# Transformer block with attention, spatial gating and product-key expert feed-forward

A Trainium2 kernel in raw Bass, and a series of changes to it. Each change is traced through the code, then its result is given.

The kernel runs one block on 512 tokens with an explicit instruction list for each engine; semaphores carry every order between engines and DMAs. For the first 384 tokens the expert layer is dense: 128 expert tiles pass through a down product, a Gelu, a multiplication by gates and an up product that accumulates in banks 1 to 6. The gates come from one-hot matmuls in 24 turns; ACT copies them into `stage[0]` and `stage[1]` by chunks of 64 tokens and stores them to `gates_dram`, from which SP reloads them for the Vector engine. For the last 128 tokens Pool gathers 256 expert rows for each token into the `rows` slots, and `row_op` consumes them on the Vector engine. The buffers of the last phase lie over memory of earlier phases, so counts such as `stored`, `stored_part`, `act_g` and `dve_row` decide when each may be written.

## The inputs

The reference program's inputs, by name, type and shape:

~~~text
x: float32 [1, 512, 1024]
c: float32 [1, 1024]
w_ada: float32 [1, 1024, 6144]
b_ada: float32 [1, 6144]
g_pre_mix: float32 [1, 1024]
g_post_mix: float32 [1, 1024]
g_pre_ffn: float32 [1, 1024]
g_post_ffn: float32 [1, 1024]
w_in: float32 [1, 1024, 1792]
attn_sinks: float32 [1, 8]
sgu_norm: float32 [1, 512]
sgu_w: float32 [1, 4, 128, 128]
sgu_b: float32 [1, 4, 128]
w_out: float32 [1, 1024, 1024]
peer_query: float32 [1, 1024, 2048]
peer_keys: float32 [1, 8, 2, 128, 128]
peer_down: float32 [1, 16384, 1024]
peer_up: float32 [1, 16384, 1024]
~~~

## The kernel

This version passes the check below. Parts that the changes do not touch are left out, as marked.

~~~python
from contextlib import ExitStack
import concourse.bass as bass
from concourse import mybir
F32 = mybir.dt.float32
F32R = mybir.dt.float32r
U32 = mybir.dt.uint32
ALU = mybir.AluOpType
ACT = mybir.ActivationFunctionType
AXX = mybir.AxisListType.X
P = 128
D = 1024
T = 512
KT = D // P
NB = T // P
HEADS, KV_HEADS, HD = 8, 2, 64
CHUNK = 64
ATT = HEADS * HD
KVW = KV_HEADS * HD
SGU = D - ATT
GROUPS = SGU // P
IN_W = ATT + 2 * KVW + 2 * SGU
K_AT, V_AT = ATT, ATT + KVW
U_AT, SV_AT = ATT + 2 * KVW, ATT + 2 * KVW + SGU
PH = 8
TOPK = 16
KEYS = 128
TILES = KEYS
EPS = 1e-6
LOWEST = -3.0e38
ADA_COLUMN_A = [2, 3, 0, 1]
ADA_ROW_1 = [4, 5]
ADA_COLUMN_B = [8, 9, 6, 7]
ADA_ROW_2 = [10, 11]
ADA_ORDER = ADA_COLUMN_A + ADA_ROW_1 + ADA_COLUMN_B + ADA_ROW_2
ADA_SLOTS = 3
SH1, SC1, SH2, SC2 = 0, 8, 24, 32
ROW_C, ROW_B, ROW_G1, ROW_G2, VECS = 0, 8, 56, 64, 72
Z_K, Z_Q, Z_V, Z_VS, Z_SV, Z_U, Z_JOBS = 0, 1, 5, 6, 7, 11, 15
Z_BANKS = [5, 6, 1, 2, 3] + [5, 6] * 5
Z_ADA = {2: 4, 3: 5, 4: 6, 5: 7, 6: 8, 7: 9, 9: 10, 10: 11}
HEAD_STEPS = 3 * 20 + 12
TB = 8
BY_POOL, BY_ACT = 2, 2
GB = NB - 1
TD = GB * P
PICKS = PH * TOPK
# ... lines 47 to 49 left out
SUMS = AT_1 + TOPK - ROWS_4
OUTS = 2 * GB
IN_FRONT, PER_HEAD, AT_PICKS, BETWEEN = 2, 5, 10, 3
TURNS, AFTER = TD // (2 * TB), 6
PICKS_G = IN_FRONT + PER_HEAD * (PH - 1) + AT_PICKS
FIRST_G = PICKS_G + BETWEEN
AFTER_G = FIRST_G + TURNS
EARLY = AFTER_G + AFTER
CHUNK_T = 64
CHUNKS = TD // CHUNK_T
TURNS_C = CHUNK_T // (2 * TB)
SLOTS = 3
assert FIRST_G % 2 == 0 and EARLY % 2 == 0
ROUNDS = (TILES - EARLY) // 2
def rounds_plan():
    steps, late = [], 0
    for r in range(ROUNDS):
        a = EARLY + 2 * r
        quota = EARLY * (r + 1) // (ROUNDS + 1) - late
        for half in range(2):
            steps.append(("D", a + half))
            for _ in range((quota + 1 - half) // 2):
                steps.append(("U", late))
                late += 1
            if r or half:
                steps.append(("U", a + half - 1))
    return steps + [("U", TILES - 1)] + [("U", n) for n in range(late, EARLY)]
PLAN = rounds_plan()
UPS = [n for kind, n in PLAN if kind == "U"]
UP_AT = {n: u for u, n in enumerate(UPS)}
assert sorted(UPS) == list(range(TILES))
AHEAD = 2
ROWS_KEPT, ROWS_HEADS, ROWS_ROUNDS = 4, 3, 2
ROWS = ROWS_KEPT + ROWS_HEADS + ROWS_ROUNDS
DOTS_HEAD, DOTS_PICKS, DOTS_TURNS = 3, 3, 16
FIRST_DOTS = 3
DOTS_ROUTING = DOTS_HEAD * (PH - FIRST_DOTS) + DOTS_PICKS
DOTS_EARLY = DOTS_ROUTING + DOTS_TURNS
assert DOTS_TURNS % ROWS_KEPT == 0
ROW_OPS = 2 * PICKS
def row_slot(n):
    if n < DOTS_ROUTING:
        return n % (ROWS_KEPT + ROWS_HEADS)
    if n < DOTS_EARLY:
        return (n - DOTS_ROUTING) % ROWS_KEPT
    k = (n - DOTS_EARLY) % (ROWS_KEPT + ROWS_ROUNDS)
    return k if k < ROWS_KEPT else k + ROWS_HEADS
def dots_by_turn(t):
    return DOTS_ROUTING + DOTS_TURNS * t // (TURNS - 1)
def row_before(n):
    return next((m for m in range(n - 1, -1, -1) if row_slot(m) == row_slot(n)), None)
def row_use(n):
    return sum(row_slot(m) == row_slot(n) for m in range(n + 1))
FREE_STEPS = 3
ROW_STEPS = len(PLAN) - FREE_STEPS
LAST_DOT = (PICKS - DOTS_EARLY) * ROW_STEPS // (ROW_OPS - DOTS_EARLY)
def rows_by_step(k):
    if k < LAST_DOT:
        return DOTS_EARLY + (PICKS - DOTS_EARLY) * (k + 1) // LAST_DOT
    if k < LAST_DOT + 2:
        return PICKS
    first = LAST_DOT + 2
    return PICKS + PICKS * min(k + 1 - first, ROW_STEPS - first) // (ROW_STEPS - first)
class Chain:
    def __init__(self, eng, sem):
        self.eng, self.sem, self.base, self.n = eng, sem, 0, 0
    def mark(self, ins):
        ins.then_inc(self.sem, 1)
        self.n += 1
    def wait(self, but=0):
        self.eng.wait_ge(self.sem, self.base + self.n - but)
    def link(self, ins):
        self.mark(ins)
        self.wait()
class Region:
    def __init__(self, nc, start, limit):
        self.nc, self.at, self.limit = nc, start, limit
# ... lines 127 to 134 left out
def build_block(nc, x, c, w_ada, b_ada, g_pre_mix, g_post_mix, g_pre_ffn, g_post_ffn, w_in, attn_sinks,
                sgu_norm, sgu_w, sgu_b, w_out, peer_query, peer_keys, peer_down, peer_up, down_t, keys_t, out):
    ctx = ExitStack()
    with ctx:
        def sem(name):
            return ctx.enter_context(nc.semaphore(name))
# ... lines 141 to 174 left out
        HTW = CHUNK + T
# ... lines 176 to 222 left out
        pqT = [r(f"pqT{i}", [T]) for i in range(2)]
        score = [r(f"score{i}", [NB, KEYS]) for i in range(2)]
        hit = [r(f"hit{i}", [NB, TOPK, TOPK]) for i in range(2)]
        rows_heads = [r(f"rows{i}", [D]) for i in range(ROWS_KEPT, ROWS_KEPT + ROWS_HEADS)]
        rows_heads_end = r.at
        r = Region(nc, heads_at, wq_at)
        cand = r("cand", [NB, SUMS])
        top = r("top", [2, NB, TOPK])
        topi = r("topi", [2, NB, TOPK], U32)
        topf = [r(f"topf{i}", [2, NB, TOPK]) for i in range(2)]
        bests = r("bests", [NB, TOPK])
        besti = r("besti", [NB, TOPK], U32)
        pair = r("pair", [2, NB, TOPK], U32)
        pairf = [r(f"pairf{i}", [2, NB, TOPK]) for i in range(2)]
        place = r("place", [NB, TOPK])
        start = r("start", [NB, TOPK])
        best = r("best", [NB, PH, TOPK])
        bsum = r("bsum", [NB, PH])
        pick = r("pick", [3, NB, PH, TOPK])
        picked_at = r.at
        number = r("number", [TOPK])
        r = Region(nc, picked_at + 64, limit)
        dots = r("dots", [PICKS])
# ... lines 246 to 257 left out
        own = [r(f"own{i}", [3, BY_POOL]) for i in range(2)]
        r = Region(nc, heads_at, picked_at)
        up = [Region(nc, rest_at, hT_at)("up0", [D])] + [r(f"up{i}", [D]) for i in range(1, SLOTS)]
        y = r("y", [D])
        r = Region(nc, hot_at, stage_at)
        uhi = [r("uhi0", [D], F32R)]
        ulo = [r("ulo0", [D], F32R)]
        ahi = [r(f"ahi{i}", [TD], F32R) for i in range(SLOTS)]
        alo = [r(f"alo{i}", [TD], F32R) for i in range(SLOTS)]
        r = Region(nc, stage_at, stage_at + KEYS * CHUNK_T * 4)
        uhi += [r(f"uhi{i}", [D], F32R) for i in range(1, SLOTS)]
        ulo += [r(f"ulo{i}", [D], F32R) for i in range(1, SLOTS)]
        gate = [r(f"gate{i}", [TD]) for i in range(SLOTS)]
        gelu = [r(f"gelu{i}", [TD]) for i in range(SLOTS)]
        rows += [r(f"rows{ROWS - 2}", [D])]
        r = Region(nc, stage_at + KEYS * CHUNK_T * 4, stage_at + 2 * KEYS * CHUNK_T * 4)
        rows += [r(f"rows{ROWS - 1}", [D])]
        yn = [r(f"yn{i}", [D]) for i in range(2)]
        junk = r("junk", [D])
        bank = [ctx.enter_context(nc.psum_tensor(f"bank{i}", [P, 512], F32)) for i in range(8)]
        gates_dram = nc.dram_tensor("gates_dram", [TILES, KEYS, TD], F32).ap()
        gel_dram = nc.dram_tensor("gel_dram", [EARLY, P, TD], F32).ap()
        x_v = x[0].rearrange("(b p) d -> b p d", p=P)
        out_v = out[0].rearrange("(b p) d -> b p d", p=P)
        ada_v = w_ada[0].rearrange("(k p) n -> p k n", p=P)
        w_in_v = w_in[0].rearrange("(k p) n -> p k n", p=P)
        w_out_v = w_out[0].rearrange("(k p) n -> p k n", p=P)
        wq_v = peer_query[0].rearrange("(k p) n -> p k n", p=P)
        down_v = down_t
        up_v = peer_up[0].rearrange("(n p) d -> n p d", p=P)
        def row(ap):
            return ap.broadcast_to([P] + list(ap.shape[1:]))
        def one(view, n):
            return view[bass.ds(n, 1)].rearrange("o p m -> (o p) m")
        def one_down(n):
            return down_v[bass.ds(n, 1)].rearrange("o p k e -> (o p) k e")
        rows_in, sgw_in, misc_in, w_out_in = sem("rows_in"), sem("sgw_in"), sem("misc_in"), sem("w_out_in")
        w_qkv_in, w_sv_in, w_u_in = sem("w_qkv_in"), sem("w_sv_in"), sem("w_u_in")
        x_in = [sem(f"x_in{i}") for i in range(NB)]
        ada_in = [sem(f"ada_in{i}") for i in range(ADA_SLOTS)]
        gp_in, keys_in = sem("gp_in"), sem("keys_in")
        wq_in = [sem(f"wq_in{i}") for i in range(2)]
        stored = [sem(f"stored{i}") for i in range(2)]
        down_in = [sem(f"down_in{i}") for i in range(2)]
        gel_out = [sem(f"gel_out{i}") for i in range(2)]
        up_in = [sem(f"up_in{i}") for i in range(SLOTS)]
        gate_in = [sem(f"gate_in{i}") for i in range(SLOTS)]
        gel_in = [sem(f"gel_in{i}") for i in range(SLOTS)]
        row_in = [sem(f"row_in{i}") for i in range(ROWS)]
        stored_part = [sem(f"stored_part{i}") for i in range(2)]
        out_done = sem("out_done")
        ident_ok, zeros_ok = sem("ident_ok"), sem("zeros_ok")
        pe_rows, pe_wT, pe_ada, pe_h1, pe_z = (sem(n) for n in ("pe_rows", "pe_wT", "pe_ada", "pe_h1", "pe_z"))
        pe_s, pe_pt, pe_o, pe_sgu, pe_mix = (sem(n) for n in ("pe_s", "pe_pt", "pe_o", "pe_sgu", "pe_mix"))
        pe_h2, pe_q, pe_sc, pe_pick = (sem(n) for n in ("pe_h2", "pe_q", "pe_sc", "pe_pick"))
        pe_g, pe_d, pe_y, pe_hn = (sem(n) for n in ("pe_g", "pe_d", "pe_y", "pe_hn"))
# ... lines 314 to 340 left out
        def _(sp):
# ... lines 342 to 345 left out
            def load_ada(n):
                q = ADA_ORDER[n]
                if n >= ADA_SLOTS:
                    sp.wait_ge(dve_ada, 2 * (n - ADA_SLOTS + 1))
                sp.dma_start(ada[n % ADA_SLOTS][:], ada_v[:, :, q * 512:q * 512 + 512]).then_inc(ada_in[n % ADA_SLOTS], 16)
# ... lines 351 to 381 left out
            def load_wq(h, s):
                sp.dma_start(wq[s][:], wq_v[:, :, bass.ds(h * 256 + s * P, P)]).then_inc(wq_in[s], 16)
            def load_down(n, s):
                sp.dma_start(down[s][:], one_down(n)).then_inc(down_in[s], 16)
            def store_gel(n, s):
                sp.wait_ge(act_gelu, n + 1)
                sp.dma_start(one(gel_dram, n), gel[s][:]).then_inc(gel_out[s], 16)
            def next_down(n, s):
                sp.wait_ge(dve_dlo, n + 1)
                load_down(n + 2, s)
# ... lines 392 to 395 left out
            def next_wq(h, s):
                sp.wait_ge(act_wq, 2 * h - 1 + s)
                sp.wait_ge(pool_wq, 2 * h - 1 + s)
                load_wq(h, s)
            def early(n):
                next_down(n, n % 2)
                store_gel(n, n % 2)
# ... lines 403 to 406 left out
            for h in range(1, PH):
# ... lines 408 to 413 left out
                    next_wq(h + 1, 1)
                for n in range(a + 2, a + PER_HEAD):
                    early(n)
            for n in range(IN_FRONT + PER_HEAD * (PH - 1), FIRST_G):
                early(n)
            def load_up(u):
                if u >= SLOTS:
                    sp.wait_ge(dve_ulo, u - SLOTS + 1)
                sp.dma_start(up[u % SLOTS][:], one(up_v, UPS[u])).then_inc(up_in[u % SLOTS], 16)
            def load_gate(u):
                if u >= SLOTS:
                    sp.wait_ge(dve_act, u - SLOTS + 1)
                sp.dma_start(gate[u % SLOTS][:], one(gates_dram, UPS[u])).then_inc(gate_in[u % SLOTS], 16)
            def load_gel(u):
                if UPS[u] < EARLY:
                    if u >= SLOTS:
                        sp.wait_ge(dve_alo, u - SLOTS + 1)
                    sp.dma_start(gelu[u % SLOTS][:], one(gel_dram, UPS[u])).then_inc(gel_in[u % SLOTS], 16)
            load_up(0)
            sp.wait_ge(act_pick, 3)
            for u in range(1, SLOTS):
                load_up(u)
            for n in range(FIRST_G, EARLY - 2):
                early(n)
            for s in range(2):
                sp.wait_ge(gel_out[s], 16 * (AFTER_G // 2))
            sp.wait_ge(stored[0], 16 * (CHUNKS // 2))
            for u in range(SLOTS):
                load_gel(u)
            early(EARLY - 2)
            sp.wait_ge(stored[1], 16 * (CHUNKS // 2 - 1))
            sp.wait_ge(stored_part[0], 32)
            for u in range(SLOTS):
                load_gate(u)
            early(EARLY - 1)
            next_down(EARLY, 0)
            def in_part0(n):
                return n < 16 or EARLY <= n < EARLY + 16
            whole_u = next(u for u, n in enumerate(UPS) if not in_part0(n))
            assert all(n < AFTER_G or n >= EARLY for n in UPS[:whole_u])
            u = SLOTS
            for kind, n in PLAN:
                if kind == "D":
                    if n + 3 < TILES:
                        next_down(n + 1, (n + 1) % 2)
                elif u < TILES:
                    if u == whole_u:
                        sp.wait_ge(stored_part[1], 32)
                        for s in range(2):
                            sp.wait_ge(gel_out[s], 16 * (EARLY // 2))
                    load_gate(u)
                    load_gel(u)
                    load_up(u)
                    u += 1
            for n, b in enumerate((GB, 0, 1, 2)):
                sp.wait_ge(dve_out, n + 1)
                sp.dma_start(out_v[b], x1[:, b, :]).then_inc(out_done, 16)
            sp.wait_ge(out_done, 16 * NB)
        @block.gpsimd
        def _(gp):
            gp.memset(ident[:], 0.0).then_inc(pool, 1)
            gp.memset(ones[:], 1.0).then_inc(ident_ok, 1)
            gp.iota(iota[:], pattern=[[1, P]], base=0, channel_multiplier=0,
                    allow_small_or_imprecise_dtypes=True).then_inc(ident_ok, 1)
# ... lines 478 to 485 left out
            gp.memset(wT[CHUNK:P, :, 0:CHUNK], 0.0).then_inc(zeros_ok, 1)
            def split_wq(h, s):
                gp.wait_ge(act_wq, 2 * h + s + 1)
                gp.tensor_tensor(wqlo[s][:], wq[s][:], wqhi[s][:].bitcast(F32), ALU.subtract).then_inc(pool_wq, 1)
            def measure_hits(h):
                gp.wait_ge(dve_pair, h + 1)
                if h:
                    gp.wait_ge(dve_sel, 2 * h)
                for s in range(2):
                    gp.tensor_tensor(hit[s][:], pairf[h % 2][:, s].unsqueeze(3).broadcast_to([P, NB, TOPK, TOPK]),
                                     iota[:, 0:TOPK].unsqueeze(1).unsqueeze(1).broadcast_to([P, NB, TOPK, TOPK]),
                                     ALU.subtract).then_inc(pool_off, 1)
            def weigh_hits(h):
                gp.wait_ge(dve_top, h + 1)
                if h + 2 < PH:
                    split_wq(h + 2, 1)
                for s in range(2):
                    gp.wait_ge(act_hit, 2 * h + s + 1)
                    gp.tensor_tensor(hit[s][:], hit[s][:],
                                     topf[h % 2][:, s].unsqueeze(2).broadcast_to([P, NB, TOPK, TOPK]),
                                     ALU.mult).then_inc(pool_hit, 1)
                if h + 3 < PH:
                    split_wq(h + 3, 0)
            def gather(n):
                before = row_before(n)
                if before is not None:
                    gp.wait_ge(dve_row, before + 1)
                gp.wait_ge(dve_ids, n % PICKS // TOPK + 1)
                table = peer_down if n < PICKS else peer_up
                at = bass.IndirectOffsetOnAxis(ap=ids[:, n % PICKS:n % PICKS + 1], axis=0)
                gp.indirect_dma_start(rows[row_slot(n)][:], None, table[0], at).then_inc(row_in[row_slot(n)], 16)
            for h in range(2):
                for s in range(2):
# ... lines 519 to 521 left out
            def gathers(until):
                nonlocal asked
                for n in range(asked, until):
                    gather(n)
                    asked = n + 1
# ... lines 527 to 534 left out
            def hot_rows(m, u):
# ... lines 536 to 540 left out
                for k in range(BY_POOL):
                    gp.tensor_scalar(gated1[u][:, TB - BY_POOL + k, :], iota[:], own[u][:, 0, k:k + 1], own[u][:, 2, k:k + 1],
                                     ALU.is_equal, ALU.mult).then_inc(pool_hot, 1)
            for t in range(TURNS):
                for u in range(2):
                    hot_rows(2 * t + u, u)
                if t:
                    gathers(dots_by_turn(max(t - 2, 0)) + ROWS_KEPT)
            gathers(DOTS_EARLY + ROWS_KEPT)
            gp.wait_ge(stored[0], 16 * (CHUNKS // 2))
            for n in range(asked, ROW_OPS):
                if n == DOTS_EARLY + ROWS_KEPT + ROWS_ROUNDS - 1:
                    gp.wait_ge(stored[1], 16 * (CHUNKS // 2 - 1))
                    gp.wait_ge(stored_part[0], 32)
                    gp.wait_ge(stored_part[1], 32)
                gather(n)
        @block.scalar
        def _(act):
            act.dma_start(sgw[:], sgu_w[0].rearrange("g i j -> i g j")).then_inc(sgw_in, 16)
            act.wait_ge(rows_in, 64)
            act.activation(vecs[0:KT, :], vecs[0:KT, :], ACT.Silu).then_inc(act_silu, 1)
# ... lines 562 to 572 left out
            def scores_out(b):
                if b >= 2:
                    act.wait_ge(pe_pt, 2 * b - 2)
                for s in range(2):
                    act.wait_ge(pe_s, 2 * b + s + 1)
                    act.activation(s_sb[b % 2][:, 4 * s:4 * s + 4, :].rearrange("p h k -> p (h k)"),
                                   bank[1 + s][:], ACT.Copy).then_inc(act_s, 1)
            def exps(b):
                act.wait_ge(dve_sub, 2 * b + 2)
                flat = s_sb[b % 2][:].rearrange("p h k -> p (h k)")
                act.activation(flat, flat, ACT.Exp).then_inc(act_exp, 1)
                act.activation(asink[b % 2][:], asink[b % 2][:], ACT.Exp).then_inc(act_exp, 1)
            def transposed_out(b):
                if b >= 2:
                    act.wait_ge(pe_o, b - 1)
                for s in range(2):
                    act.wait_ge(pe_pt, 2 * b + s + 1)
                    act.activation(pT[b % 2][:, 4 * s:4 * s + 4, :].rearrange("p h k -> p (h k)"),
                                   bank[3 + s][:], ACT.Copy).then_inc(act_pt, 1)
            def attended_out(b):
                act.wait_ge(pe_o, b + 1)
                act.activation(catT[:, 0:4, b * P:(b + 1) * P],
                               bank[3][:].rearrange("p (h q) -> p h q", h=4), ACT.Copy).then_inc(act_o, 1)
            for m in range(Z_JOBS):
                act.wait_ge(pe_z, m + 1)
                got = bank[Z_BANKS[m]]
                if m == Z_K:
                    act.activation(kT[:, CHUNK:], got[:], ACT.Copy).then_inc(act_z, 1)
                elif m < Z_V:
                    act.activation(qT[:, m - Z_Q, :], got[:], ACT.Copy, scale=HD ** -0.5).then_inc(act_z, 1)
                elif m < Z_SV:
                    dst = v if m == Z_V else vs
                    act.activation(dst[:].rearrange("p b n -> p (b n)"), got[:], ACT.Copy).then_inc(act_z, 1)
                elif m < Z_U:
                    act.activation(sv[:, m - Z_SV, :], got[:], ACT.Gelu, accum_out=svsum[:, m - Z_SV:m - Z_SV + 1]).then_inc(act_z, 1)
                else:
                    act.activation(uT[:, m - Z_U, :], got[:], ACT.Gelu).then_inc(act_z, 1)
                if m == Z_SV:
                    act.wait_ge(dve_ada, 2 * 10)
# ... lines 612 to 642 left out
            def weights_hi(h, halves, first=False):
                for s in halves:
                    act.wait_ge(wq_in[s], 16 * h + 16)
                    if not first:
                        act.wait_ge(pe_q, 2 * h - 1 + s)
                    act.activation(wqhi[s][:], wq[s][:], ACT.Copy).then_inc(act_wq, 1)
# ... lines 649 to 667 left out
            def down_hi(n, s, first=False):
                act.wait_ge(down_in[s], 8 * (n - s) + 16)
                if not first:
                    act.wait_ge(pe_d, n - 1)
                act.activation(dhi[s][:], down[s][:], ACT.Copy).then_inc(act_dhi, 1)
            def early_gelu(n, s, first=False):
                act.wait_ge(pe_d, n + 1)
                if not first:
                    act.wait_ge(gel_out[s], 8 * (n - s))
                act.activation(gel[s][:], bank[7 * s][:, 0:TD], ACT.Gelu).then_inc(act_gelu, 1)
            def early(n, s, first=False):
                early_gelu(n, s, first=first)
                down_hi(n + 2, s)
            def queries_out(h, halves, first=False):
                for s in halves:
                    act.wait_ge(pe_q, 2 * h + s + 1)
                    if not first:
                        act.wait_ge(pe_sc, 2 * h)
                    act.activation(pqT[s][:], bank[1 + s][:], ACT.Copy).then_inc(act_q, 1)
            def scores_of_out(h, halves, first=False):
                for s in halves:
                    act.wait_ge(pe_sc, 2 * h + s + 1)
                    if not first:
                        act.wait_ge(dve_half, h)
                    act.activation(score[s][:].rearrange("p b k -> p (b k)"), bank[3 + s][:],
                                   ACT.Copy).then_inc(act_sc, 1)
            def hits(h):
                for s in range(2):
                    flat = hit[s][:].rearrange("p b i j -> p (b i j)")
                    act.wait_ge(pool_off, 2 * h + s + 1)
                    act.activation(flat, flat, ACT.Abs).then_inc(act_far, 1)
                    act.wait_ge(act_far, 2 * h + s + 1)
                    act.activation(flat, flat, ACT.Relu, bias=ones[:, 0:1], scale=-1.0).then_inc(act_hit, 1)
# ... lines 701 to 734 left out
            for k in range(3):
                act.wait_ge(pe_pick, k + 1)
                act.activation(pickT[:, k, :], bank[4 + k][:, 0:TD], ACT.Copy).then_inc(act_pick, 1)
            act.wait_ge(act_pick, 3)
            def hot_rows(m, u):
                for k in range(TB - BY_ACT, TB):
                    act.activation(onehot2[u][:, k, :], iota[:], ACT.Abs, bias=pickT[:, 1, m * TB + k:m * TB + k + 1],
                                   scale=-1.0).then_inc(act_away, 1)
                act.wait_ge(act_away, BY_ACT * (m + 1))
                own = onehot2[u][:, TB - BY_ACT:, :]
                act.activation(own, own, ACT.Relu, bias=ones[:, 0:1], scale=-1.0).then_inc(act_hot, 1)
            def gates_out(w, i, u):
                for s in range(2):
                    act.wait_ge(pe_g, 4 * (TURNS_C * w + i) + 2 * u + s + 1)
                    act.activation(
                        stage[w % 2][:, :, i * (2 * TB) + u * TB + 4 * s:i * (2 * TB) + u * TB + 4 * s + 4],
                        bank[1 + 2 * u + s][:].rearrange("p (t i) -> p i t", t=4),
                        ACT.Copy).then_inc(act_g, 1)
            def store_chunk(w, keys_1, signal):
                act.dma_start(gates_dram[keys_1, :, w * CHUNK_T:(w + 1) * CHUNK_T].rearrange("i p t -> p i t"),
                              stage[w % 2][:, keys_1, :]).then_inc(signal, 16)
            def store_turns(w):
                act.wait_ge(act_g, (w + 1) * (CHUNK_T // 4))
                if w < CHUNKS - 1:
                    store_chunk(w, slice(0, KEYS), stored[w % 2])
                else:
                    store_chunk(w, slice(0, 16), stored_part[0])
                    store_chunk(w, slice(EARLY, EARLY + 16), stored_part[0])
                    store_chunk(w, slice(16, EARLY), stored_part[1])
                    store_chunk(w, slice(EARLY + 16, KEYS), stored_part[1])
# ... lines 765 to 780 left out
            def parts_hi(u):
                j = u % SLOTS
                act.wait_ge(dve_act, u + 1)
                if u >= SLOTS:
                    act.wait_ge(pe_u, u - SLOTS + 1)
                act.activation(ahi[j][:], gelu[j][:], ACT.Copy).then_inc(act_ahi, 1)
                act.wait_ge(up_in[j], 16 * (u // SLOTS + 1))
                act.activation(uhi[j][:], up[j][:], ACT.Copy).then_inc(act_uhi, 1)
            def fused_gelu(n):
                act.wait_ge(pe_d, n + 1)
                if n < EARLY + 2:
                    act.wait_ge(gel_out[n % 2], 16 * (EARLY // 2))
                else:
                    act.wait_ge(dve_act, UP_AT[n - 2] + 1)
                act.activation(gel[n % 2][:], bank[7 * (n % 2)][:, 0:TD], ACT.Gelu).then_inc(act_gelu, 1)
            for n in range(AFTER_G, EARLY):
                early(n, n % 2)
            act.wait_ge(stored[0], 16 * (CHUNKS // 2))
            for u in range(AHEAD):
                parts_hi(u)
# ... lines 801 to 825 left out
        def _(ve):
            ch = Chain(ve, dve)
            def mean_square(dst, src, width):
                return ve.tensor_scalar(dst, src, 1.0 / width, EPS, ALU.mult, ALU.add)
# ... lines 830 to 851 left out
            ch.link(ve.tensor_copy(wT[0:CHUNK, :, :], got[0:CHUNK]))
            ve.tensor_copy(wT[CHUNK:P, :, CHUNK:P], got[CHUNK:P, :, CHUNK:P]).then_inc(dve_wT, 1)
            multiply_ada(0)
            ve.wait_ge(act_ss, NB)
# ... lines 856 to 858 left out
            for b in range(NB):
                ve.tensor_scalar(xn1[:, b, :], x1[:, b, :], root[:, b:b + 1], None, ALU.mult).then_inc(dve_xn1, 1)
            def add_bias(first):
                ch.mark(ve.tensor_tensor(modc[:, first:first + KT], bank[0][:, first:first + KT],
                                         columns[:, ROW_B + first:ROW_B + first + KT], ALU.add))
            def make_scale(dst, first, row_g):
                return ve.scalar_tensor_tensor(out=dst[:], in0=modc[:, first:first + KT], scalar=1.0,
                                               in1=columns[:, row_g:row_g + KT], op0=ALU.add, op1=ALU.mult)
# ... lines 867 to 874 left out
            for j in range(0, KT, 2):
                ve.wait_ge(pe_h1, j + 1)
                ve.tensor_scalar(hT[:, j, CHUNK:], bank[1 + j % 4][:], scale1[:, j:j + 1],
                                 modc[:, SH1 + j:SH1 + j + 1], ALU.mult, ALU.add).then_inc(dve_h1, 1)
            def gate_half(n, gg, s):
                ve.wait_ge(pe_ada, n + 1)
                half = gg[:, s * 512:s * 512 + 512]
                ve.tensor_tensor(half, bank[7][:], half, ALU.add).then_inc(dve_gg, 1)
# ... lines 883 to 893 left out
            def softmax_back(b):
                s = s_sb[b % 2]
                ve.wait_ge(act_exp, 2 * b + 2)
                ch.link(ve.tensor_reduce(out=asum[:], in_=s[:], axis=AXX, op=ALU.add))
                ch.link(ve.tensor_tensor(asum[:], asum[:], asink[b % 2][:], ALU.add))
                ch.link(ve.reciprocal(asum[:], asum[:]))
                ve.tensor_tensor(s[:], s[:], asum[:].unsqueeze(2).broadcast_to([P, HEADS, P]), ALU.mult).then_inc(dve_p, 1)
            def spatial(g):
                ve.wait_ge(pe_sgu, g + 1)
                dst = catT[:, 4 + g, :]
                ch.link(ve.tensor_tensor(dst.rearrange("p (b i) -> p b i", b=NB),
                                         bank[5 + g % 2][:].rearrange("p (b i) -> p b i", b=NB),
                                         sgub[:, g].unsqueeze(1).broadcast_to([P, NB, P]), ALU.add))
                ve.tensor_tensor(dst, dst, uT[:, g, :], ALU.mult).then_inc(dve_sgu, 1)
            multiply_ada(4)
            multiply_ada(5)
# ... lines 910 to 934 left out
            for b in range(NB):
                ve.scalar_tensor_tensor(out=sv[:, b, :], in0=sv[:, b, :], scalar=root[:, 4 + b:5 + b], in1=sgun[:],
                                        op0=ALU.mult, op1=ALU.mult).then_inc(dve_vn, 1)
            softmax_back(3)
            for g in range(GROUPS):
# ... lines 940 to 944 left out
            for b in range(NB):
# ... lines 946 to 950 left out
                for s in range(2):
                    half = slice(s * 512, s * 512 + 512)
                    ve.scalar_tensor_tensor(out=xn2[:, b, half], in0=bank[1 + 2 * (b % 2) + s][:],
                                            scalar=root[:, 8 + b:9 + b], in1=gg1[:, half],
                                            op0=ALU.mult, op1=ALU.mult).then_inc(dve_mix, 1)
                ve.wait_ge(dve_mix, 2 * b + 2)
                ve.tensor_tensor(x1[:, b, :], x1[:, b, :], xn2[:, b, :], ALU.add).then_inc(dve_x1, 1)
# ... lines 958 to 960 left out
                ch.link(ve.reciprocal(root[:, 12 + b:13 + b], root[:, 12 + b:13 + b]))
                ve.tensor_scalar(xn2[:, b, :], x1[:, b, :], root[:, 12 + b:13 + b], None, ALU.mult).then_inc(dve_xn2, 1)
            add_bias(SC2)
            add_bias(SH2)
            ch.wait()
            ch.link(make_scale(scale2, SC2, ROW_G2))
            for j in range(KT + 1):
                if j < KT:
# ... lines 969 to 972 left out
                    ve.tensor_scalar(htmp[j % 2][:], bank[3 + j % 4][:], scale2[:, j:j + 1],
                                     modc[:, SH2 + j:SH2 + j + 1], ALU.mult, ALU.add).then_inc(dve_htmp, 1)
                if j >= 1:
                    ve.wait_ge(act_h2, j)
                    ve.tensor_tensor(h2lo[:, j - 1, :], htmp[(j - 1) % 2][:], h2hi[:, j - 1, :].bitcast(F32),
                                     ALU.subtract).then_inc(dve_h2, 1)
            def stand_alone():
                ve.nop(nofuse=True)
            def after_the_list(b):
                if b % 2 == 0:
                    ch.wait(but=2)
                    stand_alone()
            def top16(values, found, places, between):
                for half in range(2):
                    k = slice(8 * half, 8 * half + 8)
                    for b in range(NB):
                        if half == 1:
                            after_the_list(b)
                        elif b == 0:
                            stand_alone()
                        ch.mark(ve.max(found(b)[:, k], values(b)))
                    for b in range(NB):
                        after_the_list(b)
                        ch.mark(ve.max_index(places(b)[:, k], found(b)[:, k], values(b)))
                    if half == 0:
                        for b in range(NB):
                            after_the_list(b)
                            ch.mark(ve.match_replace(out=values(b), in_to_replace=found(b)[:, k], in_values=values(b),
                                                     imm_value=LOWEST))
                        between()
            def down_lo(n, s):
                ve.wait_ge(act_dhi, n + 1)
                ve.tensor_tensor(dlo[s][:], down[s][:], dhi[s][:].bitcast(F32), ALU.subtract).then_inc(dve_dlo, 1)
            lows = iter(range(FIRST_G))
            def next_lo():
                n = next(lows)
                down_lo(n, n % 2)
            def row_op(n):
                k = row_slot(n)
                ve.wait_ge(row_in[k], 16 * row_use(n))
                if n < PICKS:
                    ve.scalar_tensor_tensor(out=rows[k][:], in0=rows[k][:], scalar=1.0, in1=h2nat[:], op0=ALU.mult,
                                            op1=ALU.mult, accum_out=dots[:, n:n + 1]).then_inc(dve_row, 1)
                elif n == PICKS:
                    ve.wait_ge(act_g3, 1)
                    ve.tensor_tensor(coef[:], gel3[:], gate3[:], ALU.mult).then_inc(dve_coef, 1)
                    ve.wait_ge(dve_coef, 1)
                    ve.tensor_scalar(y[:], rows[k][:], coef[:, 0:1], None, ALU.mult).then_inc(dve_row, 1)
                else:
                    ve.wait_ge(dve_row, n)
                    ve.scalar_tensor_tensor(out=y[:], in0=rows[k][:], scalar=coef[:, n - PICKS:n - PICKS + 1], in1=y[:],
                                            op0=ALU.mult, op1=ALU.add).then_inc(dve_row, 1)
            def select(h):
                ve.wait_ge(pool_hit, 2 * h + 2)
                for s in range(2):
                    ve.tensor_reduce(out=pick[:, s, :, h, :],
                                     in_=hit[s][:], axis=AXX, op=ALU.add).then_inc(dve_sel, 1)
            def expert_numbers(h):
                ve.wait_ge(dve_sel, 2 * h + 2)
                if h:
                    ve.wait_ge(dve_ids, h)
                ch.link(ve.scalar_tensor_tensor(out=number[:], in0=pick[:, 0, GB, h, :], scalar=float(KEYS),
                                                in1=pick[:, 1, GB, h, :], op0=ALU.mult, op1=ALU.add))
                ve.tensor_copy(ids[:, h * TOPK:(h + 1) * TOPK], number[:]).then_inc(dve_ids, 1)
            def sums(h, between):
                ch.wait()
                for at, a, a_end, wide in ((0, 0, ROWS_16, TOPK), (AT_4, ROWS_16, ROWS_4, 4), (AT_1, ROWS_4, TOPK, 1)):
                    tall = a_end - a
                    last = ve.tensor_tensor(
                        cand[:, :, at:at + tall * wide].rearrange("p b (i j) -> p b i j", i=tall),
                        top[:, 0, :, a:a_end].unsqueeze(3).broadcast_to([P, NB, tall, wide]),
                        top[:, 1, :, 0:wide].unsqueeze(2).broadcast_to([P, NB, tall, wide]), ALU.add)
                    if a_end < TOPK:
                        ch.mark(last)
                last.then_inc(dve_half, 1)
                ch.wait()
                ve.wait_ge(dve_half, h + 1)
                top16(lambda b: cand[:, b], lambda b: bests[:, b, :], lambda b: besti[:, b, :], between)
            def picks_of(h):
                ve.tensor_copy(topf[h % 2][:], topi[:]).then_inc(dve_top, 1)
                ch.wait()
                ch.mark(ve.tensor_copy(best[:, :, h, :], bests[:]))
                ch.mark(ve.tensor_single_scalar(pair[:, 0], besti[:], 4, op=ALU.logical_shift_right))
                ch.mark(ve.tensor_single_scalar(pair[:, 1], besti[:], 2, op=ALU.logical_shift_right))
                ch.mark(ve.tensor_copy(place[:], besti[:]))
                ch.wait()
                ch.link(ve.tensor_copy(pairf[h % 2][:], pair[:]))
                a, b = pairf[h % 2][:, 0], pairf[h % 2][:, 1]
                ch.link(ve.scalar_tensor_tensor(out=a, in0=b, scalar=float(ROWS_16 - AT_4 // 4), in1=a,
                                                op0=ALU.add, op1=ALU.max))
                ch.link(ve.scalar_tensor_tensor(out=a, in0=place[:], scalar=float(ROWS_4 - AT_1), in1=a,
                                                op0=ALU.add, op1=ALU.max))
                ch.link(ve.tensor_scalar(start[:], a, 4.0, float(AT_4 - 4 * ROWS_16), ALU.mult, ALU.add))
                ch.link(ve.scalar_tensor_tensor(out=start[:], in0=a, scalar=float(TOPK), in1=start[:],
                                                op0=ALU.mult, op1=ALU.min))
                ch.link(ve.scalar_tensor_tensor(out=start[:], in0=a, scalar=float(AT_1 - ROWS_4), in1=start[:],
                                                op0=ALU.add, op1=ALU.min))
                ve.tensor_tensor(b, place[:], start[:], ALU.subtract).then_inc(dve_pair, 1)
# ... lines 1071 to 1103 left out
            ve.tensor_tensor(pick[:, 2], best[:], bsum[:].unsqueeze(3).broadcast_to([P, NB, PH, TOPK]),
                             ALU.mult).then_inc(dve_pick, 1)
            next_lo()
            select(PH - 1)
# ... lines 1108 to 1114 left out
            def hot_rows(m, u):
# ... lines 1116 to 1119 left out
                for k in range(TB - BY_POOL):
                    ve.tensor_scalar(gated1[u][:, k, :], iota[:], pickT[:, 0, m * TB + k:m * TB + k + 1],
                                     pickT[:, 2, m * TB + k:m * TB + k + 1], ALU.is_equal, ALU.mult).then_inc(dve_hot, 1)
            for u in range(2):
                hot_rows(u, u)
# ... lines 1125 to 1136 left out
            def activations(u):
                j = u % SLOTS
                got = gelu[j] if UPS[u] < EARLY else gel[UPS[u] % 2]
                if UPS[u] < EARLY:
                    ve.wait_ge(gel_in[j], 16 * sum(UPS[m] < EARLY for m in range(j, u + 1, SLOTS)))
                else:
                    ve.wait_ge(act_gelu, UPS[u] + 1)
                    if u >= SLOTS:
                        ve.wait_ge(dve_alo, u - SLOTS + 1)
                ve.wait_ge(gate_in[j], 16 * (u // SLOTS + 1))
                ve.tensor_tensor(gelu[j][:], got[:], gate[j][:], ALU.mult).then_inc(dve_act, 1)
            def parts_lo(u):
                j = u % SLOTS
                ve.wait_ge(act_ahi, u + 1)
                ve.tensor_tensor(alo[j][:], gelu[j][:], ahi[j][:].bitcast(F32), ALU.subtract).then_inc(dve_alo, 1)
                ve.wait_ge(act_uhi, u + 1)
                ve.tensor_tensor(ulo[j][:], up[j][:], uhi[j][:].bitcast(F32), ALU.subtract).then_inc(dve_ulo, 1)
            for n in range(AFTER_G, EARLY):
                down_lo(n, n % 2)
            for n in range(EARLY, EARLY + 2):
# ... lines 1157 to 1174 left out
            def residual(b, normed):
                ve.tensor_tensor(x1[:, b, :], x1[:, b, :], normed[:], ALU.add).then_inc(dve_out, 1)
# ... lines 1177 to 1199 left out
        def _(pe):
# ... lines 1201 to 1338 left out
            def query_part(s, k):
                pe.matmul(bank[1 + s][:], wqhi[s][:, k, :], h2hi[:, k, :], start=k == 0, stop=False)
                pe.matmul(bank[1 + s][:], wqhi[s][:, k, :], h2lo[:, k, :], start=False, stop=False)
                return pe.matmul(bank[1 + s][:], wqlo[s][:, k, :], h2hi[:, k, :], start=False, stop=k == KT - 1)
# ... lines 1343 to 1418 left out
            def gate_products(m, u, first=False):
                pe.wait_ge(dve_hot, (1 + TB - BY_POOL) * (m + 1))
                for s in range(2):
# ... lines 1422 to 1424 left out
                    if not first:
                        pe.wait_ge(act_g, 2 * m + s - 3)
                    for k in range(4):
                        last = pe.matmul(bank[1 + 2 * u + s][:, k * P:(k + 1) * P], onehot2[u][:, 4 * s + k, :],
                                         gated1[u][:, 4 * s + k, :], start=True, stop=True)
                    last.then_inc(pe_g, 1)
            def gates_turn(t, e, first=False):
                for u in range(2):
                    gate_products(2 * t + u, u, first=first)
                multiply_down(FIRST_G + t, e)
# ... lines 1435 to 1438 left out
            def up_part(j, q, first=False, last=False):
                got = bank[1 + q]
                tokens, half = slice((q // 2) * P, (q // 2 + 1) * P), slice((q % 2) * 512, (q % 2) * 512 + 512)
                pe.matmul(got[:], ahi[j][:, tokens], uhi[j][:, half], start=first, stop=False)
                pe.matmul(got[:], ahi[j][:, tokens], ulo[j][:, half], start=False, stop=False)
                return pe.matmul(got[:], alo[j][:, tokens], uhi[j][:, half], start=False, stop=last)
            def multiply_up(u):
                pe.wait_ge(dve_alo, u + 1)
                pe.wait_ge(dve_ulo, u + 1)
                for q in range(OUTS):
                    done = up_part(u % SLOTS, q, first=u == 0)
                done.then_inc(pe_u, 1)
            def multiply_last_ups():
                last = (TILES - 2, TILES - 1)
                pe.wait_ge(dve_alo, TILES)
                pe.wait_ge(dve_ulo, TILES)
                for b in range(GB):
                    for u in last:
                        for q in (2 * b, 2 * b + 1):
                            done = up_part(u % SLOTS, q, last=u == last[1])
                            if u == last[1]:
                                done.then_inc(pe_y, 1)
            pe.wait_ge(act_g, TD // 4)
            u = 0
            for kind, n in PLAN:
# ... lines 1464 to 1469 left out
_INS = ["x", "c", "w_ada", "b_ada", "g_pre_mix", "g_post_mix", "g_pre_ffn", "g_post_ffn", "w_in", "attn_sinks",
        "sgu_norm", "sgu_w", "sgu_b", "w_out", "peer_query", "peer_keys", "peer_down", "peer_up"]
def kernel(**inputs):
# ... lines 1473 to 1481 left out
    args = [nc.dram_tensor(n, a.shape, mybir.dt.from_np(a.dtype), kind="ExternalInput").ap() for n, a in arrays.items()]
    result = nc.dram_tensor("out_x", arrays["in_x"].shape, F32, kind="ExternalOutput").ap()
# ... lines 1484 to 1487 left out
~~~

## The check

Each version is built for the chip and then run in the instruction-level simulator with its race detector on. The run must end, and the outputs must be finite and agree with the reference within bounds. A version can fail by a data race (a PSUM bank conflict among them), a semaphore race, a deadlock, NaN or inf, wrong values, a read of memory that it has not written, or a refusal by the build. The simulator fills memory that was never written with NaN and refuses most reads of bytes that still belong to an earlier tile.

## Change 1, to the kernel above

~~~diff
--- before.py
+++ after.py
@@ -549,7 +549,7 @@
             gathers(DOTS_EARLY + ROWS_KEPT)
             gp.wait_ge(stored[0], 16 * (CHUNKS // 2))
             for n in range(asked, ROW_OPS):
-                if n == DOTS_EARLY + ROWS_KEPT + ROWS_ROUNDS - 1:
+                if n == DOTS_EARLY + ROWS_KEPT:
                     gp.wait_ge(stored[1], 16 * (CHUNKS // 2 - 1))
                     gp.wait_ge(stored_part[0], 32)
                     gp.wait_ge(stored_part[1], 32)
~~~

The change moves the Pool queue's waits on stored[1], stored_part[0] and stored_part[1] one gather earlier, to the first gather of the last loop. Two things are to be checked: whether the chunk stores behind those waits can finish without the gather now held behind them, and whether asked is at most DOTS_EARLY + ROWS_KEPT when the loop begins, so that the equality is met.

`store_turns` issues the stores behind these waits on the ACT queue: w = 1 and 3 on `stored[1]` (32), and w = 5 as two stores on each `stored_part` (32). The last call needs `act_g` at 96, which is 24 turns of four copies of gate products. Pool issues all 48 `hot_rows` and the gathers up to 37 before the loop. `dots_by_turn(23)` is 18 + 16 = 34, so rows 0 to 33 are due by the end of the turns. Row 38 is due at `rows_by_step(3)` = 39, in the steps of `PLAN`, and PE has waited for `act_g` at 96 before its own steps. The stores do not need gather 38, and no circle forms.

The turns call `gathers` with at most `dots_by_turn(21)` + 4 = 36. `gathers(DOTS_EARLY + ROWS_KEPT)` then ends with n = 37 and leaves `asked` at 38. The loop starts at 38 and meets the equality on its first trip. Gather 38 fills `rows7` over `stage[0]`, gather 39 fills `rows8` over `stage[1]`, and both follow all the stores.

Verdict: it passes the check.

Result: the version passed the check.

## Change 2, on top of change 1

~~~diff
--- before.py
+++ after.py
@@ -78,6 +78,8 @@
 UPS = [n for kind, n in PLAN if kind == "U"]
 UP_AT = {n: u for u, n in enumerate(UPS)}
 assert sorted(UPS) == list(range(TILES))
+GSET = 4
+assert EARLY % GSET == 0 and TILES % GSET == 0 and 2 * GSET <= 16
 AHEAD = 2
 ROWS_KEPT, ROWS_HEADS, ROWS_ROUNDS = 4, 3, 2
 ROWS = ROWS_KEPT + ROWS_HEADS + ROWS_ROUNDS
@@ -264,18 +266,20 @@
         ulo = [r("ulo0", [D], F32R)]
         ahi = [r(f"ahi{i}", [TD], F32R) for i in range(SLOTS)]
         alo = [r(f"alo{i}", [TD], F32R) for i in range(SLOTS)]
+        gelu = [r(f"gelu{i}", [TD]) for i in range(2)]
         r = Region(nc, stage_at, stage_at + KEYS * CHUNK_T * 4)
         uhi += [r(f"uhi{i}", [D], F32R) for i in range(1, SLOTS)]
         ulo += [r(f"ulo{i}", [D], F32R) for i in range(1, SLOTS)]
-        gate = [r(f"gate{i}", [TD]) for i in range(SLOTS)]
-        gelu = [r(f"gelu{i}", [TD]) for i in range(SLOTS)]
-        rows += [r(f"rows{ROWS - 2}", [D])]
+        gelu += [r("gelu2", [TD])]
+        gate = [[r(f"gate{g}_0", [CHUNKS, GSET, CHUNK_T])] for g in range(2)]
         r = Region(nc, stage_at + KEYS * CHUNK_T * 4, stage_at + 2 * KEYS * CHUNK_T * 4)
-        rows += [r(f"rows{ROWS - 1}", [D])]
+        for g in range(2):
+            gate[g].append(r(f"gate{g}_1", [CHUNKS, GSET, CHUNK_T]))
+        rows += [r(f"rows{i}", [D]) for i in range(ROWS_KEPT + ROWS_HEADS, ROWS)]
         yn = [r(f"yn{i}", [D]) for i in range(2)]
         junk = r("junk", [D])
         bank = [ctx.enter_context(nc.psum_tensor(f"bank{i}", [P, 512], F32)) for i in range(8)]
-        gates_dram = nc.dram_tensor("gates_dram", [TILES, KEYS, TD], F32).ap()
+        gates_dram = nc.dram_tensor("gates_dram", [CHUNKS, KEYS, TILES, CHUNK_T], F32).ap()
         gel_dram = nc.dram_tensor("gel_dram", [EARLY, P, TD], F32).ap()
         x_v = x[0].rearrange("(b p) d -> b p d", p=P)
         out_v = out[0].rearrange("(b p) d -> b p d", p=P)
@@ -301,7 +305,7 @@
         down_in = [sem(f"down_in{i}") for i in range(2)]
         gel_out = [sem(f"gel_out{i}") for i in range(2)]
         up_in = [sem(f"up_in{i}") for i in range(SLOTS)]
-        gate_in = [sem(f"gate_in{i}") for i in range(SLOTS)]
+        gate_in = [[sem(f"gate_in{g}_{i}") for i in range(2)] for g in range(2)]
         gel_in = [sem(f"gel_in{i}") for i in range(SLOTS)]
         row_in = [sem(f"row_in{i}") for i in range(ROWS)]
         stored_part = [sem(f"stored_part{i}") for i in range(2)]
@@ -420,10 +424,10 @@
                 if u >= SLOTS:
                     sp.wait_ge(dve_ulo, u - SLOTS + 1)
                 sp.dma_start(up[u % SLOTS][:], one(up_v, UPS[u])).then_inc(up_in[u % SLOTS], 16)
-            def load_gate(u):
-                if u >= SLOTS:
-                    sp.wait_ge(dve_act, u - SLOTS + 1)
-                sp.dma_start(gate[u % SLOTS][:], one(gates_dram, UPS[u])).then_inc(gate_in[u % SLOTS], 16)
+            def load_gates(n):
+                g, k = int(n >= EARLY), n % EARLY // GSET
+                sp.dma_start(gate[g][k % 2][:], gates_dram[:, :, n:n + GSET, :].rearrange("w p i t -> p w i t")
+                             ).then_inc(gate_in[g][k % 2], 16)
             def load_gel(u):
                 if UPS[u] < EARLY:
                     if u >= SLOTS:
@@ -438,32 +442,35 @@
             for s in range(2):
                 sp.wait_ge(gel_out[s], 16 * (AFTER_G // 2))
             sp.wait_ge(stored[0], 16 * (CHUNKS // 2))
+            sp.wait_ge(act_g, TD // 4)
             for u in range(SLOTS):
                 load_gel(u)
             early(EARLY - 2)
+            next_down(EARLY - 1, 1)
             sp.wait_ge(stored[1], 16 * (CHUNKS // 2 - 1))
             sp.wait_ge(stored_part[0], 32)
-            for u in range(SLOTS):
-                load_gate(u)
-            early(EARLY - 1)
+            for n in (0, EARLY):
+                load_gates(n)
+            store_gel(EARLY - 1, 1)
             next_down(EARLY, 0)
-            def in_part0(n):
-                return n < 16 or EARLY <= n < EARLY + 16
-            whole_u = next(u for u, n in enumerate(UPS) if not in_part0(n))
-            assert all(n < AFTER_G or n >= EARLY for n in UPS[:whole_u])
+            assert all(n < AFTER_G or n >= EARLY for n in UPS[:SLOTS])
             u = SLOTS
             for kind, n in PLAN:
                 if kind == "D":
                     if n + 3 < TILES:
                         next_down(n + 1, (n + 1) % 2)
                 elif u < TILES:
-                    if u == whole_u:
-                        sp.wait_ge(stored_part[1], 32)
+                    if u == SLOTS:
                         for s in range(2):
                             sp.wait_ge(gel_out[s], 16 * (EARLY // 2))
-                    load_gate(u)
                     load_gel(u)
                     load_up(u)
+                    for first in range(0, TILES, GSET):
+                        if first % EARLY and max(UP_AT[first - 2], SLOTS) == u:
+                            sp.wait_ge(stored_part[1], 32)
+                            if first % EARLY >= 2 * GSET:
+                                sp.wait_ge(dve_act, UP_AT[first - GSET - 1] + 1)
+                            load_gates(first)
                     u += 1
             for n, b in enumerate((GB, 0, 1, 2)):
                 sp.wait_ge(dve_out, n + 1)
@@ -751,8 +758,7 @@
                         bank[1 + 2 * u + s][:].rearrange("p (t i) -> p i t", t=4),
                         ACT.Copy).then_inc(act_g, 1)
             def store_chunk(w, keys_1, signal):
-                act.dma_start(gates_dram[keys_1, :, w * CHUNK_T:(w + 1) * CHUNK_T].rearrange("i p t -> p i t"),
-                              stage[w % 2][:, keys_1, :]).then_inc(signal, 16)
+                act.dma_start(gates_dram[w, :, keys_1, :], stage[w % 2][:, keys_1, :]).then_inc(signal, 16)
             def store_turns(w):
                 act.wait_ge(act_g, (w + 1) * (CHUNK_T // 4))
                 if w < CHUNKS - 1:
@@ -1143,8 +1149,11 @@
                     ve.wait_ge(act_gelu, UPS[u] + 1)
                     if u >= SLOTS:
                         ve.wait_ge(dve_alo, u - SLOTS + 1)
-                ve.wait_ge(gate_in[j], 16 * (u // SLOTS + 1))
-                ve.tensor_tensor(gelu[j][:], got[:], gate[j][:], ALU.mult).then_inc(dve_act, 1)
+                g, k = int(UPS[u] >= EARLY), UPS[u] % EARLY // GSET
+                ve.wait_ge(gate_in[g][k % 2], 16 * (k // 2 + 1))
+                ve.tensor_tensor(gelu[j][:].rearrange("p (w t) -> p w t", w=CHUNKS),
+                                 got[:].rearrange("p (w t) -> p w t", w=CHUNKS),
+                                 gate[g][k % 2][:, :, UPS[u] % GSET, :], ALU.mult).then_inc(dve_act, 1)
             def parts_lo(u):
                 j = u % SLOTS
                 ve.wait_ge(act_ahi, u + 1)
~~~

The change loads gates in sets of GSET tiles from a re-laid gates_dram into double-buffered gate, and moves gelu, gate and rows within the reused regions. Two things are to be checked: whether each write into gelu, gate and rows waits for the last access to the bytes beneath, and whether load_gates fills every set before activations reads it and after the buffer's previous set is read.

Over `stage[1]` now lie two gate buffers of 6144 bytes, `rows7`, `rows8`, two `yn` and `junk`: 32768 bytes, exactly its size. The rows are first written by gathers 38 and 39, and Pool waits at 38 for `stored[1]` and both `stored_part`. `gelu2` and `gate[g][0]` lie over `stage[0]`, and SP writes them after `stored[0]` reaches 48, the stores of w = 0, 2 and 4. For `gelu0` and `gelu1` in the hot region, `act_g` at 96 follows all 48 `gate_products`, the last readers of `onehot2` and `gated1`. `gate[g][1]` is loaded after `stored_part[1]` as well. Each write is ordered.

Sets 0 and 80 lie in keys 0:16 and 80:96, which `stored_part[0]` covers. Any other set is loaded at u = max(`UP_AT[first - 2]`, 3): set 4 at u = 3, while tile 4 is used at u = 5. Set k is load k // 2 + 1 of `gate_in[g][k % 2]`, the count that `activations` waits for. Reuse waits for tile first - 5, the last of the set two earlier and at least three positions before u.

Verdict: it passes the check.

Result: the version passed the check.

## Change 3, on top of change 2

~~~diff
--- before.py
+++ after.py
@@ -446,12 +446,11 @@
             for u in range(SLOTS):
                 load_gel(u)
             early(EARLY - 2)
-            next_down(EARLY - 1, 1)
             sp.wait_ge(stored[1], 16 * (CHUNKS // 2 - 1))
             sp.wait_ge(stored_part[0], 32)
             for n in (0, EARLY):
                 load_gates(n)
-            store_gel(EARLY - 1, 1)
+            early(EARLY - 1)
             next_down(EARLY, 0)
             assert all(n < AFTER_G or n >= EARLY for n in UPS[:SLOTS])
             u = SLOTS
@@ -465,13 +464,13 @@
                             sp.wait_ge(gel_out[s], 16 * (EARLY // 2))
                     load_gel(u)
                     load_up(u)
-                    for first in range(0, TILES, GSET):
-                        if first % EARLY and max(UP_AT[first - 2], SLOTS) == u:
-                            sp.wait_ge(stored_part[1], 32)
-                            if first % EARLY >= 2 * GSET:
-                                sp.wait_ge(dve_act, UP_AT[first - GSET - 1] + 1)
-                            load_gates(first)
                     u += 1
+                    ahead = UPS[u - 1] + 2
+                    if ahead % GSET == 0 and ahead not in (EARLY, TILES):
+                        sp.wait_ge(stored_part[1], 32)
+                        if ahead % EARLY >= 2 * GSET:
+                            sp.wait_ge(dve_act, UP_AT[ahead - GSET - 1] + 1)
+                        load_gates(ahead)
             for n, b in enumerate((GB, 0, 1, 2)):
                 sp.wait_ge(dve_out, n + 1)
                 sp.dma_start(out_v[b], x1[:, b, :]).then_inc(out_done, 16)
~~~

The change restores early(EARLY - 1) after the first gate loads and picks later sets from UPS[u - 1] + 2 in place of the search over first. Two things are to be checked: whether that rule, applied from u = SLOTS on, issues load_gates for every set that activations waits for, and whether next_down(EARLY - 1, 1) can follow the stored[1] and stored_part[0] waits without a cycle.

`PLAN` gives `UPS` = 0, 1, 2, 80, 3, 4, 81, 5, 82, 6 and so on. SP's loop starts at u = 3, so in `ahead = UPS[u - 1] + 2` the tile runs over 80, 3, 4, 81, 5, 82. Set 4 would need tile 2, which stands at position 2, before the loop. Only sets 0 and 80 are loaded ahead of it, so `load_gates(4)` is never issued. The next load into `gate[0][1]` is set 12, with tile 10 at u = 15.

Tile 4 is at u = 5 with k = 1, so `activations(5)` waits for `gate_in[0][1]` at 16 while it is 0. `parts_hi(5)` waits for `dve_act` at 6 and `parts_lo(5)` for `act_ahi` at 6, so `dve_ulo` stays at 5. At u = 8 `load_up` waits for `dve_ulo` at 6, ahead of the load at u = 15. The Vector engine and SP wait for each other.

`next_down(EARLY - 1, 1)` waits for `dve_dlo` at 80 and loads tile 81. The stores need `act_g` at 96, whose last turn runs `multiply_down` for tile 73, so this move closes no circle. The missing set 4 alone stops the run.

Verdict: it deadlocks.

Result: the version deadlocked.

~~~text
DeadlockException: Deadlock detected!
simulate(): machine quiescent with 12 timeline(s) still parked — deadlock:
  Core 0: DVE waits for SP, SP waits for DVE.
  Core 0: DVE is stuck at I-7447 (TensorTensor, kernel.py:1153): gate_in0_1 (Sem128) is 0 and must be >= 16. SP I-696 (DMACopy, kernel.py:429) would add 16, but comes 20 instructions after I-658, where SP is stuck; 8 more instructions would add to it.
  Core 0: SP is stuck at I-658 (DMACopy, kernel.py:426): dve_ulo (Sem222) is 5 and must be >= 6. DVE I-7453 (TensorTensor, kernel.py:1161) would add 1, but comes 3 instructions after I-7447, where DVE is stuck; 122 more instructions would add to it.
[cut]
~~~
